# A change to a kernel

A Trainium2 kernel in raw Bass. Each change is traced through the code before it is run; then its result is given, and at the end why.

## The inputs

From the reference program:

~~~python
D_MODEL = 1024
BATCH = 1
SEQ = 512
DEPTH = 1
DEC_BATCH = 8
DEC_SEQ = 1
PAST_LEN = 2048
PAGE_SIZE = 128
MLA_HEADS = 8
MLA_NOPE = 64
MLA_ROPE = 32
MLA_V = 64
MLA_Q_RANK = 384
MLA_KV_RANK = 256
MLA_ROW = MLA_KV_RANK + MLA_ROPE
DSA_HEADS = 8
DSA_KV_HEADS = 2
DSA_HEAD_DIM = 64
DSA_GROUP = DSA_HEADS // DSA_KV_HEADS
IDX_HEADS = 8
IDX_DIM = 64
TOPK_MAX = 256
D_MIX = MLA_HEADS * MLA_V + DSA_HEADS * DSA_HEAD_DIM
N_BUCKETS = 32
MAX_DISTANCE = 128
ROPE_THETA = 10000.0
D_FF = ((8 * D_MODEL + 3 * 256 - 1) // (3 * 256)) * 256
Q_BLOCK = 128
EPS = 1e-6
IN_SPLITS = (MLA_Q_RANK, MLA_KV_RANK, MLA_ROPE,
             DSA_HEADS * DSA_HEAD_DIM, DSA_KV_HEADS * DSA_HEAD_DIM, DSA_KV_HEADS * DSA_HEAD_DIM,
             IDX_HEADS * IDX_DIM, IDX_DIM, IDX_HEADS)
D_IN = sum(IN_SPLITS)
MLA_SCALE = (MLA_NOPE + MLA_ROPE) ** -0.5
DSA_SCALE = DSA_HEAD_DIM ** -0.5
IDX_SCALE = (IDX_DIM * IDX_HEADS) ** -0.5
kernel_name = 'hymba_mla_dsa_adaln_decode_step'
~~~

The reference program's inputs, by name, type and shape:

~~~text
x_prompt: float32 [1, 512, 1024]
x_sample: float32 [8, 1, 1024]
c_prompt: float32 [1, 1024]
c_sample: float32 [8, 1024]
cache_mla: float32 [1, 160, 128, 288]
cache_kv: float32 [1, 160, 128, 2, 2, 64]
cache_idx: float32 [1, 160, 128, 64]
page_table: int32 [8, 16]
rel_bias: float32 [32, 8]
w_ada: float32 [1, 1024, 6144]
b_ada: float32 [1, 6144]
g_norm_mix: float32 [1, 1024]
g_norm_ffn: float32 [1, 1024]
w_in: float32 [1, 1024, 2024]
g_q_lat: float32 [1, 384]
w_uq: float32 [1, 384, 8, 96]
g_kv_lat: float32 [1, 256]
w_ukv: float32 [1, 256, 8, 128]
g_mla_q_nope: float32 [1, 64]
g_mla_q_rope: float32 [1, 32]
g_mla_k_nope: float32 [1, 64]
g_mla_k_rope: float32 [1, 32]
g_dsa_q: float32 [1, 64]
g_dsa_k: float32 [1, 64]
g_out: float32 [1, 1024]
w_out: float32 [1, 1024, 1024]
w_ffn_in: float32 [1, 1024, 5632]
w_ffn_out: float32 [1, 2816, 1024]
~~~

## The kernel

This version passes the check below. Parts that the changes do not touch are left out, as marked.

~~~python
from contextlib import ExitStack
import numpy as np
import concourse.bass as bass
from concourse import mybir
F32 = mybir.dt.float32
F32R = mybir.dt.float32r
I32 = mybir.dt.int32
ALU = mybir.AluOpType
ACT = mybir.ActivationFunctionType
AXX = mybir.AxisListType.X
RMAX = bass.bass_isa.ReduceOp.max
RADD = bass.bass_isa.ReduceOp.add
D, SEQ, NB, PAST, PAGE = 1024, 512, 8, 2048, 128
NPG = PAST // PAGE
H, NOPE, ROPE, VD = 8, 64, 32, 64
# ... lines 16 to 23 left out
T = SEQ + NB
HT = T // 2
KD = D // 128
# ... lines 27 to 33 left out
G_MIX, G_FFN, G_OUT, G_QL, G_KVL, G_Q, G_KN, G_KR, G_DQ, G_DK, N_GAIN = 0, 8, 16, 24, 27, 29, 30, 30, 31, 32, 33
def shape_constants():
    f = np.float32
    mats = np.zeros((6, 128, 128), f)
    mats[0] = np.eye(128)
    mats[1] = np.eye(128)[::-1]
    mats[2] = 1.0
    mats[3, :64, :64] = mats[3, 64:, 64:] = 1.0
    mats[4, :64, :64] = 1.0 / NOPE
    mats[4, 64:96, 64:96] = 1.0 / ROPE
    half = ROPE // 2
    for j in range(half):
        mats[5, 64 + half + j, 64 + j] = -1.0
        mats[5, 64 + j, 64 + half + j] = 1.0
# ... lines 48 to 66 left out
    sel = np.zeros((128, 192), f)
    sel[rows, ((rows // 8) % 2) * 32 + rows // 16] = 1.0
    sel[rows, 64 + rows % 8] = 1.0
    r64 = np.arange(64)
    sel[r64, 72 + r64 // 8] = 1.0
    sel[rows, 80] = rows % 8
    sel[rows, 96 + rows % 32] = 1.0
    sel_b = (np.arange(NB)[:, None] == (rows // 16)[None, :]).astype(f)
    return {"k_sel": sel, "k_selb": sel_b, "k_mats": mats.transpose(1, 0, 2).copy(), "k_rope": rope, "k_onehot": onehot,
# ... lines 76 to 86 left out
def build(nc, a, o):
    U = units()
    stack = ExitStack()
    with stack as ctx:
        place = {}
        def sb(name, shape, dt=F32):
            place[name] = (nc.sbuf_base + 31) // 32 * 32
            return ctx.enter_context(nc.sbuf_tensor(name, shape, dt))
# ... lines 95 to 97 left out
        def sem(name):
            if name not in sems:
                sems[name] = ctx.enter_context(nc.semaphore(name))
            return sems[name]
        xT = sb("xT", [128, KD, T])
        hT = sb("hT", [128, KD, T])
        wide = sb("wide", [128, 24, T])
        r1 = sb("r1", [128, 8320])
        qiz = sb("qiz", [128, 8, T])
        wring = sb("wring", [128, 5632])
# ... lines 108 to 112 left out
        tok = sb("tok", [128, 5, 608])
        msk = sb("msk", [128, 1152])
        wukv = sb("wukv", [128, 2, H * 128])
        rope = sb("rope", [QK, 2, T])
        mats = sb("mats", [128, 6, 128])
        modT = sb("modT", [128, 48, 9])
        amod = sb("amod", [128, 2, 8, 9])
        gT = sb("gT", [128, N_GAIN + 48])
# ... lines 121 to 124 left out
        psV = ctx.enter_context(nc.psum_tensor("psV", [128, 2, 2, 512], F32))
        ident, flip, ones = mats[:, 0, :], mats[:, 1, :], mats[:, 2, :]
        block64, block96, rot96 = mats[:, 3, :], mats[0:QK, 4, 0:QK], mats[0:QK, 5, 0:QK]
        qcat, kcat, qz = wide[:, 0:8, :], wide[:, 8:16, :], wide[:, 16:24, :]
        wflat = wide[:].rearrange("p a t -> p (a t)")
        xtok = hT[:].rearrange("p a t -> p (a t)")[:, 0:4096].rearrange("p (t d) -> p t d", t=4)
        xs9 = qiz[:].rearrange("p a t -> p (a t)")
        xsam, cin, csil, gin = xs9[0:8, 0:1024], xs9[0:9, 1024:2048], xs9[0:9, 2048:3072], xs9[0:N_GAIN + 48, 3072:3200]
        cT = r1[:, 8000:8256].rearrange("p (k c) -> p k c", k=8)
        apart = [wflat[:, 7768 + x * 256:8024 + x * 256] for x in range(2)]
        strip_sum = lambda: sel[:, 96:105]
        bT = gT[:, N_GAIN:N_GAIN + 48]
        sqx = r1[:, 0:KD * T].rearrange("p (k t) -> p k t", k=KD)
        sq = r1[:, 0:4 * T].rearrange("p (k t) -> p k t", k=4)
        raw = r1[:, 4 * T:6 * T].rearrange("p (k t) -> p k t", k=2)
        sd = r1[:, 8 * T:10 * T].rearrange("p (k t) -> p k t", k=2)
        wuq = r1[:, 10 * T:10 * T + 2304].rearrange("p (k n) -> p k n", k=3)
        qlatT = wflat[:, 8 * T:11 * T].rearrange("p (k t) -> p k t", k=3)
        rtmp = r1[:, 6 * T:7 * T]
# ... lines 144 to 146 left out
        A_SS = nA; nA += 1
# ... lines 148 to 192 left out
        rb = r1[:, 0:1024].rearrange("p (s n) -> p s n", s=2)
        vm = r1[:, 1024:3072].rearrange("p (t n) -> p t n", t=4)
        sS = r1[:, 3072:4608].rearrange("p (s n) -> p s n", s=3)
        sP = r1[:, 4608:6144].rearrange("p (s n) -> p s n", s=3)
        sPT = r1[:, 6144:7680].rearrange("p (s n) -> p s n", s=3)
        ohn, g8, rbias = r1[0:32, 3072:3456], r1[0:8, 3456:3840], r1[0:32, 3840:3848]
# ... lines 199 to 201 left out
        trev, toep = wring[:, 0:2048], wring[:, 2050:4098]
        by_sample = lambda x: wring[:, x * 136:(x + 1) * 136].rearrange("p (b s) -> p b s", b=NB)
        sct, key_i, key_hi, key_lo, above, equal, before = (by_sample(x) for x in range(7))
        as_int = lambda w: w.bitcast(I32)
        thr, cand, step_up, counts, room = (wring[:, 952 + 8 * x:960 + 8 * x] for x in range(5))
        ends = wring[:, 992:1008]
        earlier = wring[:, 1008:1136]
        totals = psA[:, 0, 1, :]
        ip = r1[:, 3848:5896].rearrange("p (s n) -> p s n", s=2)
        kiT = r1[:, 0:1024].rearrange("p (s n) -> p s n", s=2)
        irel = r1[:, 6144:7168]
        w1 = r1[:, 7168:8320]
        sel = sb("sel", [128, 192])
# ... lines 215 to 231 left out
        bm64, s64, ohf = r1[0:64, 0:2049], r1[0:64, 2049:4098], r1[0:32, 2049:4098]
        qs8 = r1[0:NB, 3072:3840]
        pgs = wflat[:, 0:9216].rearrange("p (s j n) -> p s j n", s=2, j=NPG)
        kx = [psV[:, x, :, 0:260] for x in range(2)]
        lps = [psA[:, x, 0, :] for x in range(2)]
        krps, ropeps, latp = psA[:, 0, 1, :], psA[:, 1, 1, 0:128], psA[:, 1, 1, 0:256]
        sq2 = [wring[:, 3072 + x * 512:3584 + x * 512] for x in range(2)]
        krow, krT, ropeS = wflat[:, 11264:11776], wring[:, 4096:4608], wring[:, 4608:4736]
# ... lines 240 to 242 left out
        pm32 = [r1[:, 6208 + x * 544:6752 + x * 544].rearrange("p (j h) -> p j h", h=32) for x in range(2)]
# ... lines 244 to 248 left out
        kdT = wring[:, 3072:4096].rearrange("p (s n) -> p s n", s=2)
        ptd = wring[:, 4096:5184].rearrange("p (j r) -> p j r", j=17)
        ptb = wring[:, 5184:5456].rearrange("p (s j h) -> p s j h", s=2, j=17)
        olb = r1[:, 4160:6208].rearrange("p (b r) -> p b r", b=NB)
        olT = wflat[:, 11776:11904].rearrange("p (k r) -> p k r", k=2)
        kvp = [w.rearrange("p (j n) -> p j n", j=NPG) for w in (qflat[:, 0:4096], wflat[:, 0:4096], wflat[:, 4608:8704])]
        V_ORDER = (6, 7, 5, 0, 1, 2, 3, 4)
        V_LOADS = [16 * n for n in (3, 3, 2, 4, 4, 3, 5, 5)]
        od = wflat[0:8, 9728:10752].rearrange("p (b n) -> p b n", b=NB)
        odT = wflat[:, 10752:10816].rearrange("p (b h) -> p b h", b=NB)
# ... lines 259 to 266 left out
        r1_r, wring_r = rounded("r1", [128, 8320]), rounded("wring", [128, 5632])
        hT_r, qiz_r, wide_r = rounded("hT", [128, KD, T]), rounded("qiz", [128, 8, T]), rounded("wide", [128, 24, T])
        wide_flat_r = wide_r[:].rearrange("p a t -> p (a t)")
        tok_r, wukv_r = rounded("tok", [128, 5 * 608]), rounded("wukv", [128, 2 * H * 128])
# ... lines 271 to 275 left out
        msk_r = rounded("msk", [128, 1152])
        winraw = [wring[:, s * 1024:(s + 1) * 1024] for s in range(4)]
        winlow = [wring_r[:, s * 1024:(s + 1) * 1024] for s in range(4)]
        winhigh = [wring_r[:, 4096:5120], msk_r[:, 0:1024]]
        wraw = [wring[:, s * 1024:(s + 1) * 1024] for s in range(SPLIT)]
        wlow = [wring_r[:, s * 1024:(s + 1) * 1024] for s in range(SPLIT)]
        whigh = [r1_r[:, 5200 + s * 1024:6224 + s * 1024] for s in range(3)] + [wring_r[:, 4096:5120]]
        WD = KF // 2 * 128
        draw = [wring[:, s * WD:(s + 1) * WD] for s in range(SPLIT)]
        dlow = [wring_r[:, s * WD:(s + 1) * WD] for s in range(SPLIT)]
        qizflat_r = qiz_r[:].rearrange("p a t -> p (a t)")
        dhigh = [qizflat_r[:, 0:WD], qizflat_r[:, WD:2 * WD], r1_r[:, 5200:5200 + WD], r1_r[:, 5200 + WD:5200 + 2 * WD]]
        xhigh, xlow = qiz_r, hT_r
        alow = wide_r
        ahigh = ([r1_r[:, k * T:(k + 1) * T] for k in range(8)] + [wide_r[:, 22 + k, :] for k in range(2)] +
                 [tok_r[:, k * T:(k + 1) * T] for k in range(5)] + [wukv_r[:, k * T:(k + 1) * T] for k in range(3)] +
                 [latT_r[:, k, :] for k in range(2)] + [kT_r[:], vT_r[:]])
        pieces = lambda w: w.rearrange("p (k n) -> p k n", n=128)
        sa = lambda n: psA[:, n % 2]
# ... lines 295 to 303 stand in the diff
        kr_spread, tokens_stored = sem("kr_spread"), sem("tokens_stored")
        sq_written = sem("sq_written")
        idx_acc, bias_loaded, bias_out, trev_loaded, toep_done = sem("idx_acc"), sem("bias_loaded"), sem("bias_out"), sem("trev_loaded"), sem("toep_done")
        mask_done, stats_ready, exp_done, p_ready, pv_done, o_free = (sem(x) for x in ("mask_done", "stats_ready", "exp_done", "p_ready", "pv_done", "o_free"))
        mixed, sq2_written, x_new, h2_scaled, h2_done = (sem(x) for x in ("mixed", "sq2_written", "x_new", "h2_scaled", "h2_done"))
        y_stored = [sem(f"y_stored{s}") for s in range(2)]
        ptab_loaded, qs_gained, w1_ready, irel_ready, wz_ready, pn_ready = (sem(x) for x in (
            "ptab_loaded", "qs_gained", "w1_ready", "irel_ready", "wz_ready", "pn_ready"))
        far_loaded, mask_out, mask_back, top_done, bm_ready = (sem(x) for x in ("far_loaded", "mask_out", "mask_back", "top_done", "bm_ready"))
        idx_pages = [sem(f"idx_pages{x}") for x in range(2)]
        mla_pages = [sem(f"mla_pages{x}") for x in range(2)]
        kv_rows = [sem(f"kv_rows{x}") for x in range(3)]
        lat_turned, lat_high, lat_split, kx_full, kx_squared, kx_dotted, page_sums, ss_ready = (sem(x) for x in (
            "lat_turned", "lat_high", "lat_split", "kx_full", "kx_squared", "kx_dotted", "page_sums", "ss_ready"))
        kr_packed, kr_turned, kr_taken, rope_full, rope_taken, rope_read = (sem(x) for x in (
            "kr_packed", "kr_turned", "kr_taken", "rope_full", "rope_taken", "rope_read"))
        aq_rounded, aq_done, qrope_zero, qrope_done, tab_high, tab_done, tab_q, ssn_ready, ssn_root = (sem(x) for x in (
            "aq_rounded", "aq_done", "qrope_zero", "qrope_done", "tab_high", "tab_done", "tab_q", "ssn_ready", "ssn_root"))
        smax, gmax, shifted, p_exp, psum_ready, gsum, pm_ready = (sem(x) for x in ("smax", "gmax", "shifted", "p_exp", "psum_ready", "gsum", "pm_ready"))
        lat_pv, lat_out, s64_ready, p64_exp, p64_ready, ptb_ready, d_pv, d_out = (sem(x) for x in (
            "lat_pv", "lat_out", "s64_ready", "p64_exp", "p64_ready", "ptb_ready", "d_pv", "d_out"))
        rows_ready = sem("rows_ready")
        new_score, new_in, cnt_ready, cnt_total = (sem(x) for x in ("new_score", "new_in", "cnt_ready", "cnt_total"))
        totals_read = sem("totals_read")
        STEPS = 32
        mix_s, neg_set, new_sums = sem("mix_s"), sem("neg_set"), sem("new_sums")
        tail_w = [sem(f"tail_w{s}") for s in range(4)]
        down_w = [sem(f"down_w{s}") for s in range(4)]
        down_used, w_high, w_split, x_high, x_split, a_high, a_split = (sem(x) for x in ("down_used", "w_high", "w_split", "x_high", "x_split", "a_high", "a_split"))
        in_high, in_split, h_high, h_split = (sem(x) for x in ("in_high", "in_split", "h_high", "h_split"))
        normed = [i for i in range(len(U)) if kind(U[i][0]) in NORMED]
        roped = [i for i in range(len(U)) if kind(U[i][0]) in ROPED]
        UI = {U[i][0]: i for i in range(len(U))}
        def gain_col(name, t):
            k = kind(name)
# ... lines 339 to 370 stand in the diff
            sp.dma_start(selb[:], a["k_selb"]).then_inc(const_loaded, 16)
            sp.dma_start(onlyc[:], a["k_only"]).then_inc(const_loaded, 16)
            for r in range(8):
                sp.dma_start(ptab[r:128:8, :], bass.AP(a["page_table"].tensor, 0, [[1, NPG], [NPG, NB]]),
# ... lines 375 to 381 stand in the diff
                name = U[i][0]
                k = kind(name)
                j = int(name[-1]) if name[-1].isdigit() else 0
                if k == "q":
                    parts = [(0, C_Q + j * 64, 64), (64, C_Q + (j + 4) * 64, 64)]
                elif k == "kidx":
                    parts = [(0, C_KI, 64), (64, C_KI, 64)]
                elif k == "widx":
                    parts = [(0, C_WI, 8), (8, 0, 120)]
                else:
                    c = {"qlat": t * 128, "v": C_V, "kvlat": C_KV + t * 128, "krope": C_KR - 64, "k": C_K,
                         "qi": C_QI + j * 128}[k]
                    parts = [(0, c, 128)]
# ... lines 395 to 405 stand in the diff
            sp.dma_start(rbias, a["rel_bias"]).then_inc(bias_loaded, 16)
            sp.wait_ge(v_free, V_BIAS + 1)
            sp.dma_start(bias_rows, g8).then_inc(bias_out, 16)
            sp.wait_ge(bias_out, 16)
            sp.dma_start(trev.rearrange("p (h n) -> p h n", h=H),
                         bass.AP(bias_rows.tensor, 0, [[1, 128], [384, 8], [1, 256]])).then_inc(trev_loaded, 16)
            sp_decode(sp)
            sp_tail(sp)
        class Link:
            def __init__(self, v):
                self.v, self.n = v, 0
            def __call__(self, ins):
                self.n += 1
                ins.then_inc(dve_chain, 1)
                self.v.wait_ge(dve_chain, self.n)
        def sp_decode(sp):
            sp.wait_ge(new_score, 1)
            sp.dma_start(sct[127:128, :, NPG:NPG + 1], small[0:NB, 32:33], allow_slow_non_contiguous=True).then_inc(new_in, 16)
            sp.wait_ge(top_done, 1)
# ... lines 425 to 470 left out
                sp.wait_ge(a_free, A_Y + t + 1)
                dst = o["y_p"][0, t * 128:(t + 1) * 128, :] if t < 4 else o["y_s"][:, 0, :]
                sp.dma_start(dst, yt[0:w, t % 2, :]).then_inc(y_stored[t % 2], 16)
            sp.wait_ge(y_stored[0], 48)
            sp.wait_ge(y_stored[1], 32)
        def win_count(n):
            c = 0
            for m in range(n % 4, n + 1, 4):
                k = kind(U[win_tiles[m][0]][0])
                c += 4 if k in ("q", "kidx", "widx") else 2
            return 16 * c
        def pe_program(pe):
            def sumsq(job, src, need, count):
                if job >= 2:
                    pe.wait_ge(a_free, job - 1)
                pe.wait_ge(need, count)
                for hf in range(2):
                    for k in range(KD):
# ... lines 489 to 495 stand in the diff
                out = sa(n).rearrange("p b n -> p (b n)")
                if j < 4:
                    for k in range(KD):
                        mm = pe.transpose(out[:, k * 128:(k + 1) * 128], xtok[:, j, k * 128:(k + 1) * 128], ident)
                elif j == 4:
                    for k in range(KD):
                        mm = pe.transpose(out[:, k * 8:k * 8 + 8], xsam[:, k * 128:(k + 1) * 128], ident[0:8, 0:8])
                elif j == 5:
                    pe.wait_ge(c_silu, 1)
# ... lines 505 to 535 stand in the diff
                if i < len(U):
                    name, nt, rows = U[i]
                    k = kind(name)
                    j = int(name[-1]) if name[-1].isdigit() else 0
                    for t in range(nt):
                        n = A_proj[i][t]
                        pe.wait_ge(a_free, n - 1)
                        if i < 15:
                            pe.wait_ge(in_split, wn + 1)
                            high, low = pieces(winhigh[wn % 2]), pieces(winlow[wn % 4])
                            wn += 1
                            for kk in range(KD):
                                if wn == 1:
                                    pe.wait_ge(h_split, kk + 2)
                                for w, x in ((high, hT_hi), (high, hT_lo), (low, hT_hi)):
                                    for hf in range(2):
                                        mm = pe.matmul(sa(n)[:, hf, 0:HT], w[:, kk, :], x[:, kk, hf * HT:(hf + 1) * HT],
                                                       start=(kk == 0 and w is high and x is hT_hi), stop=(kk == KD - 1 and w is low),
                                                       skip_group_check=True)
# ... lines 555 to 559 left out
                        else:
                            pe.wait_ge(norm_done, normed.index(UI["kvlat"]) + 1)
                            src, nk = latT, 2
                            lhs = lambda kk: wukv[:, kk, j * 128:j * 128 + 64]
# ... lines 564 to 625 left out
            for t in range(4):
                n = A_VM + t
                pe.wait_ge(a_free, n - 1)
                for k in range(2):
                    mm = pe.matmul(sa(n)[:, 0, :], latT[:, k, t * 128:(t + 1) * 128],
                                   wukv[:, k, :].rearrange("p (h d) -> p h d", h=H)[:, :, 64:128], start=(k == 0), stop=(k == 1))
# ... lines 632 to 645 left out
            for h in range(H):
                mm = pe.transpose(sa(n)[0:NB, h // 4, (h % 4) * QK:(h % 4 + 1) * QK], qcat[0:QK, h, SEQ:T], ident[0:QK, 0:QK])
            mm.then_inc(a_full, 1)
            for k in range(2):
                pe.wait_ge(a_free, A_UT + k - 1)
                out = sa(A_UT + k).rearrange("p b n -> p (b n)")
                for h in range(H):
                    mm = pe.transpose(out[:, h * 128:(h + 1) * 128], wukv[:, k, h * 128:(h + 1) * 128], ident)
                mm.then_inc(a_full, 1)
            n = A_AQ
            pe.wait_ge(a_free, n)
            for k in range(2):
                for h in range(H):
                    c = (k * 8 + h) * 8
                    mm = pe.matmul(sa(n)[:, 0, c:c + 8], ukT[:, k, h * 128:(h + 1) * 128], qcat[0:64, h, SEQ:T], start=True, stop=True,
                                   skip_group_check=True)
            mm.then_inc(a_full, 1)
            pe.wait_ge(v_free, V_KN - 1)
            for k in range(2):
# ... lines 665 to 671 stand in the diff
            pe.wait_ge(pn_ready, 1)
            for h in range(H):
                mm = pe.matmul(sv(V_WC + 1)[0:NB, 0, h:h + 1], irel[:, h * 8:h * 8 + 8], ones[:, 0:1], start=True, stop=True,
                               skip_group_check=True)
            mm.then_inc(v_full, 1)
            pe.wait_ge(w1_ready, 5)
            def idx_product(n):
                b, g = divmod(n, 2)
                pe.wait_ge(a_free, A_IP + n + 1)
                return pe.matmul(sv(V_IS)[:, g, :], w1[:, b * 128:(b + 1) * 128], kiT[:, n % 2, :], start=(b == 0), stop=(b == 7),
                                 skip_group_check=True)
            for x in range(17):
                if x < 16:
                    b, g = divmod(x, 2)
                    pe.wait_ge(idx_pages[b % 2], 16 * (b // 2 + 1))
                    pe.wait_ge(a_free, A_IP + x - 1)
                    for y in range(4):
                        c = g * 512 + y * 128
                        mm = pe.transpose(sa(A_IP + x)[:, 0, y * 128:(y + 1) * 128], ip[:, b % 2, c:c + 128], ident)
# ... lines 691 to 704 left out
            for u in range(-1, NA + 2):
# ... lines 706 to 722 left out
                if u >= 2:
# ... lines 724 to 728 left out
                    for kt in range(qt + 1):
                        vv = vm[:, kt, h * 64:(h + 1) * 64] if g == 0 else tok[:, kt, 416 + (h // 4) * 64:480 + (h // 4) * 64]
                        mm = pe.matmul(psV[p0:p0 + 64, pair % 2, 1, 0:128], vv, sPT[:, (u - 2) % 3, kt * 128:(kt + 1) * 128],
# ... lines 732 to 738 left out
        def pe_decode(pe):
# ... lines 740 to 782 left out
            def weigh(b):
                pe.wait_ge(pm_ready, b + 1)
                pe.wait_ge(rope_taken, min(b + 2, NB))
                for j in range(NPG + 1):
                    rows = pgs[:, b % 2, j, 0:KVR] if j < NPG else tok[:, 4, 0:KVR]
# ... lines 788 to 811 left out
            for k in range(2):
                for b in range(NB):
                    c = k * 64 + b * 8
                    mm = pe.matmul(sa(n)[:, 0, c:c + 8], olb[:, b, k * 128:(k + 1) * 128], sel[:, 64:72], start=True, stop=True,
# ... lines 816 to 819 left out
            for h in range(H):
                for k in range(2):
                    mm = pe.matmul(sv(V_OV)[(h % 2) * 64:(h % 2) * 64 + 64, 0, (h // 2) * 8:(h // 2) * 8 + 8],
                                   wukv[:, k, h * 128 + 64:(h + 1) * 128], olT[:, k, :].rearrange("p (b h) -> p h b", b=NB)[:, h, :],
# ... lines 824 to 871 left out
            for t in range(NB):
# ... lines 873 to 877 left out
                for j in range(NPG):
                    pe.matmul(psV[0:8, par, 1, 0:128], ptb[:, par, j, :], kvp[t % 3][:, j, 128:256], start=(j == 0), stop=False, skip_group_check=True)
                pe.matmul(psV[0:8, par, 1, 0:128], ptb[0:NB, par, NPG, :], tok[0:NB, 4, 416:544], start=False, stop=True,
# ... lines 881 to 887 left out
        def pe_tail(pe):
            for g in range(2):
# ... lines 890 to 892 left out
                for hf in range(2):
                    for k in range(4):
                        mm = pe.matmul(sa(n)[:, hf, 0:HT], ones, sqx[:, 4 * g + k, hf * HT:(hf + 1) * HT], start=(k == 0), stop=(k == 3))
                mm.then_inc(a_full, 1)
            def passes(low, high, src, out, k0=0, nk=KD, last=KD, need=None):
# ... lines 898 to 918 left out
            for hf in range(2):
                for k in range(KD):
                    mm = pe.matmul(sa(n)[:, hf, 0:HT], ones, sqx[:, k, hf * HT:(hf + 1) * HT], start=(k == 0), stop=(k == KD - 1))
# ... lines 922 to 943 left out
                        pe.wait_ge(v_free, i * 2 + (V_DN + m - 1))
                    passes(pieces(dlow[s]), pieces(dhigh[s]), down, sv(V_DN + m), half * (KF // 2), KF // 2, KF,
                           need if m == 0 else None).then_inc((down_used, v_full)[half], 1)
            down_turn(0, (a_split, 1, 0))
            with pe.Fori(1, 4) as i:
                down_turn(i)
            pe.wait_ge(x_new, 16)
            for t in range(5):
                n, w = A_Y + t, (128 if t < 4 else NB)
                pe.wait_ge(a_free, n - 1)
                out = sa(n).rearrange("p b n -> p (b n)")
                for k in range(KD):
                    mm = pe.transpose(out[0:w, k * 128:(k + 1) * 128], xT[:, k, t * 128:t * 128 + w], ident)
                mm.then_inc(a_full, 1)
        SQ, s = {}, 0
        for i in normed:
            SQ[i] = s
            s += U[i][1]
# ... lines 962 to 968 stand in the diff
                act.wait_ge(a_full, n + 1)
                src = sa(n).rearrange("p b n -> p (b n)")
                if j < 4:
                    dst, src = xT[:, :, j * 128:(j + 1) * 128], src.rearrange("p (k n) -> p k n", k=KD)
                elif j == 4:
                    dst, src = xT[:, :, SEQ:T], src[:, 0:64].rearrange("p (k n) -> p k n", k=KD)
                elif j == 5:
                    dst, src = cT[:, :, 0:9], src[:, 0:72].rearrange("p (k n) -> p k n", k=KD)
                else:
                    dst, src = gT[:], src[:, 0:N_GAIN + 48]
                A(dst, src, ACT.Identity).then_inc(a_free, 1)
            act.wait_ge(a_free, A_XT[4] + 1)
            for k in range(KD):
                A(sqx[:, k, :], xT[:, k, :], ACT.Square).then_inc(sq_written, 1)
            act.wait_ge(eps_set, 1)
            act.wait_ge(a_full, A_SS + 1)
            A(halves(sd[:, 0, :]), sa(A_SS)[:, :, 0:HT], ACT.Sqrt, scale=1.0 / D, bias=epsc[:]).then_inc(a_free, 1)
            act.wait_ge(hT_done, 1)
            A(hT_hi[:, :, SEQ:T], hT[:, :, SEQ:T], ACT.Identity).then_inc(h_high, 1)
            for k in range(KD):
                act.wait_ge(hT_scaled, k + 1)
                A(hT_hi[:, k, 0:SEQ], hT[:, k, 0:SEQ], ACT.Identity, bias=modT[:, k, 0:1]).then_inc(h_high, 1)
            act.wait_ge(zeroed, 2)
            def win_high(n):
                act.wait_ge(win_w[n % 4], win_count(n))
                if n >= 2:
                    pi, pt = win_tiles[n - 2]
                    act.wait_ge(a_full, A_proj[pi][pt] + 1)
                A(winhigh[n % 2], winraw[n % 4], ACT.Identity).then_inc(in_high, 1)
            win_high(0)
            win_high(1)
            wn = 0
            for i in range(len(U) + 1):
                if i < len(U):
                    name, nt, rows = U[i]
                    k = kind(name)
# ... lines 1005 to 1015 stand in the diff
                            m = normed.index(i)
                            if k == "qlat":
                                dst = qlatT[:, t, :]
                            elif k == "kvlat":
                                dst = latT[:, t, :]
                            else:
                                if m >= 2:
                                    act.wait_ge(norm_done, m - 1)
                                dst = raw[0:rows, m % 2, :]
                            A(halves(dst), src, ACT.Identity).then_inc(a_free, 1)
                        elif k == "qi":
                            A(halves(qiz[0:64, 2 * j, :]), src[0:64], ACT.Identity)
                            A(halves(qiz[64:128, 2 * j + 1, :]), src[64:128], ACT.Identity).then_inc(a_free, 1)
                        else:
                            dst = {"v": vT[:], "kidx": kidxT[:], "widx": widxT}[k]
                            A(halves(dst), src, ACT.Identity).then_inc(a_free, 1)
                if i - 1 in A_norm:
                    name, nt, rows = U[i - 1]
# ... lines 1034 to 1041 left out
            for t in range(5):
# ... lines 1043 to 1045 left out
                A(tok[0:w, t, 0:256], sa(n)[0:w, 0, 0:256], ACT.Identity)
                A(tok[0:w, t, 256:288], sa(n)[0:w, 0, 256 + 64:256 + 96], ACT.Identity)
                A(tok[0:w, t, 288:608], sa(n)[0:w, 1, 0:320], ACT.Identity).then_inc(a_free, 1)
# ... lines 1049 to 1079 left out
            for u in range(NA + 2):
# ... lines 1081 to 1094 left out
                if u >= 3 and u % 2 == 1:
# ... lines 1096 to 1098 left out
                    A(mixT[:, 4 * g + h // 2, qt * 128:(qt + 1) * 128], psV[:, pair % 2, 1, 0:128], ACT.Identity).then_inc(o_free, 1)
            act_decode(act)
            act_tail(act)
        def act_decode(act):
# ... lines 1103 to 1176 left out
            for t, b in enumerate(V_ORDER):
                act.wait_ge(d_pv, t + 1)
                A(od[:, b, :], psV[0:8, t % 2, 1, 0:128], ACT.Identity).then_inc(d_out, 1)
            act.wait_ge(a_full, A_OD + 1)
            A(odT.rearrange("p b h -> p (b h)"), sa(A_OD)[:, 0, 0:64], ACT.Identity).then_inc(a_free, 1)
        def act_tail(act):
# ... lines 1183 to 1185 left out
            for k in range(KD):
                A(sqx[:, k, :], mixT[:, k, :], ACT.Square).then_inc(sq2_written, 1)
# ... lines 1188 to 1191 left out
            for k in range(KD):
                A(sqx[:, k, :], xT[:, k, :], ACT.Square).then_inc(sq2_written, 1)
            act.wait_ge(a_full, A_SS2 + 1)
            A(halves(sd[:, 0, :]), sa(A_SS2)[:, :, 0:HT], ACT.Sqrt, scale=1.0 / D, bias=epsc[:]).then_inc(a_free, 1)
            for k in range(KD):
# ... lines 1197 to 1210 left out
                    act.wait_ge(y_stored[t % 2], 16 * (t // 2))
                A(yt[0:w, t % 2, :], sa(n)[0:w].rearrange("p b n -> p (b n)"), ACT.Identity).then_inc(a_free, 1)
        def dve_program(v):
            link = Link(v)
            v.memset(gin, 0.0)
            v.memset(epsc[:], EPS).then_inc(eps_set, 1)
            v.memset(cT, 0.0).then_inc(c_zeroed, 1)
            def ada_sums(c):
                v.wait_ge(ada_full, c + 1)
                v.tensor_copy(apart[c % 2], psV[:, 1, c % 2, 0:256]).then_inc(ada_part, 1)
            def ada_bias(c):
                v.wait_ge(ada_sum, c + 1)
                v.tensor_tensor(modT[:, 2 * c:2 * c + 2, :], psV[:, 1, c % 2, 256:274].rearrange("p (m c) -> p m c", m=2),
                                bT[:, 2 * c:2 * c + 2].unsqueeze(2).broadcast_to([128, 2, 9]), ALU.add).then_inc(ada_done, 1)
            def mod_gain(w, sc, done):
                v.wait_ge(ada_done, done)
                link(v.scalar_tensor_tensor(amod[:, w], modT[:, sc:sc + 8, :], 1.0,
                                            gT[:, w * 8:w * 8 + 8].unsqueeze(2).broadcast_to([128, 8, 9]), ALU.add, ALU.mult))
# ... lines 1229 to 1239 stand in the diff
            v.wait_ge(zeroed, 2)
            def win_low(n):
                v.wait_ge(in_high, n + 1)
                v.tensor_tensor(winlow[n % 4], winraw[n % 4], winhigh[n % 2].bitcast(F32), ALU.subtract).then_inc(in_split, 1)
            win_low(0)
            wn = 0
            for i in range(len(U) + 2):
                if i < 15:
                    for t in range(U[i][1]):
                        wn += 1
                        if wn < len(win_tiles):
                            win_low(wn)
                        if 3 <= wn <= 18:
                            ada_sums(wn + 5)
                        if 4 <= wn <= 18:
                            ada_bias(wn + 4)
                if i == 14:
                    ada_bias(23)
# ... lines 1258 to 1315 left out
            v.memset(qrope[:], 0.0).then_inc(qrope_zero, 1)
            v.wait_ge(qrope_zero, 1)
            v.wait_ge(rope_done, len(roped))
            for x in range(4):
                ins = v.tensor_copy(qrope[32 * x:32 * x + 32].rearrange("p b (s h) -> p s h b", s=4)[:, x], qcat[64:96, :, SEQ:T])
            ins.then_inc(qrope_done, 1)
            v.wait_ge(ptab_loaded, 128)
            v.tensor_scalar(rows_of[:], ptab[:], 8.0, sel[:, 80:81], ALU.mult, ALU.add).then_inc(rows_ready, 1)
            link(v.memset(w1, 0.0))
            v.memset(ptd[:, NPG, :], 0.0)
            v.wait_ge(norm_done, len(normed))
            v.tensor_scalar(qcat[0:64, :, SEQ:T], qcat[0:64, :, SEQ:T], gT[0:64, G_KN:G_KN + 1], None, ALU.mult).then_inc(qs_gained, 1)
            w1v = w1.rearrange("p (b x) -> p b x", x=144)
            for p0, c in ((0, 0), (64, 8)):
                for odd in range(2):
                    v.tensor_copy(w1v[p0:p0 + 64, :, c + odd:c + 8:2],
                                  qiz[odd * 64:odd * 64 + 64, odd:8:2, SEQ:T].rearrange("p h b -> p b h")).then_inc(w1_ready, 1)
            link(v.tensor_copy(qd[:].rearrange("p (b h) -> p b h", b=NB), qz[:, :, SEQ:T].rearrange("p h b -> p b h")))
            link(v.memset(qdz[:], 0.0))
# ... lines 1335 to 1341 stand in the diff
            v.wait_ge(v_free, V_WC + 1)
            v.tensor_scalar(wz[:], sel[:, 0:64], small[:, 8:9], None, ALU.mult).then_inc(wz_ready, 1)
            v.tensor_tensor(irel[:, 0:64].rearrange("p (h b) -> p h b", h=H), qiz[:, :, SEQ:T],
                            kidxT[:, SEQ:T].unsqueeze(1).broadcast_to([128, H, NB]), ALU.mult).then_inc(pn_ready, 1)
            v.wait_ge(v_full, V_WC + 2)
            v.tensor_scalar(small[0:NB, 16:24], sv(V_WC + 1)[0:NB, 0, 0:8], 0.0, None, ALU.max).then_inc(v_free, 1)
            v.wait_ge(v_free, V_WC + 2)
            link(v.tensor_tensor_reduce(small[0:NB, 24:32], small[0:NB, 16:24], wtok[0:NB, 4, :], 1.0, 0.0, ALU.mult, ALU.add,
                                        small[0:NB, 32:33]))
            v.memset(sct[:, :, NPG:NPG + 1], TAKEN).then_inc(new_score, 1)
            v.wait_ge(new_sums, 1)
            v.tensor_reduce(ssnew[:], heads(pnsq), AXX, ALU.add).then_inc(ssn_ready, 1)
            v.wait_ge(a_free, A_QS + 1)
            q8 = heads(qs8)
            link(v.tensor_tensor(newp, heads(knew), q8[:, :, 0:NOPE], ALU.mult))
            link(v.tensor_reduce(snew, newp, AXX, ALU.add))
            link(v.tensor_tensor(newp[:, :, 0:ROPE], tok[0:NB, 4, KVR:ROW].unsqueeze(1).broadcast_to([NB, H, ROPE]), q8[:, :, NOPE:QK], ALU.mult))
            link(v.tensor_reduce(rnew, newp[:, :, 0:ROPE], AXX, ALU.add))
            v.wait_ge(ssn_root, 1)
# ... lines 1361 to 1466 left out
        def dve_decode(v, link):
            G = NB * NPG
            def table(x):
                w = wukv[:].rearrange("p k (h d) -> p (k h) d", h=H)[:, :, 0:NOPE].rearrange("p (g h) d -> p g h d", g=4)
# ... lines 1471 to 1545 left out
            v.tensor_tensor_reduce(small[0:64, 0:8], sv(V_SN)[0:64, 0, 0:8], sel[0:64, 72:80], 1.0, 0.0, ALU.mult, ALU.add,
# ... lines 1547 to 1554 left out
            v.tensor_scalar(small[0:64, 0:8], sel[0:64, 72:80], s64[:, PAST:PAST + 1], None, ALU.mult).then_inc(p64_ready, 1)
# ... lines 1556 to 1636 left out
        def modulate(v, link, w):
            v.wait_ge(a_free, (A_SS, A_SS2)[w] + 1)
# ... lines 1639 to 1649 left out
            for k in range(KD + 1):
                if k < KD:
# ... lines 1652 to 1657 left out
        def pool_program(g):
            g.memset(tok[:, 4, :], 0.0).then_inc(zeroed, 1)
# ... lines 1660 to 1662 left out
            for t in range(5):
# ... lines 1664 to 1670 left out
                for (c0, c1), dst in zip(((0, 288), (288, 544), (544, 608)), outs):
                    g.dma_start(dst, tok[0:w, t, c0:c1]).then_inc(tokens_stored, 16)
# ... lines 1673 to 1734 left out
_INS = ["x_prompt", "x_sample", "c_prompt", "c_sample", "cache_mla", "cache_kv", "cache_idx", "page_table",
        "rel_bias", "w_ada", "b_ada", "g_norm_mix", "g_norm_ffn", "w_in", "g_q_lat", "w_uq", "g_kv_lat", "w_ukv",
# ... lines 1737 to 1752 left out
~~~

## The check

Each version is built for the chip and then run in the instruction-level simulator with its race detector on. The run must end, and the outputs must be finite and agree with the reference within bounds. A version can fail by a data race, a semaphore race, a deadlock, NaN or inf, wrong values, a read of memory that it has not written, or a refusal by the build. The simulator fills memory that was never written with NaN and refuses most reads of bytes that still belong to an earlier tile. The race detector takes semaphore waits and drains, with what follows from them, as order. Queue order serves between TensorE's matmuls and transposes, except in the row-tile case below; on another engine it does not order a compute instruction's write after an earlier compute instruction's read, whatever the distance. It also counts as data races, when nothing orders them, two engines on one PSUM bank and 32-partition quadrant, reads included; two matmuls from different row tiles of one tiling mode into one bank and quadrant; and two Pool instructions in which different Q7 cores both read or both write the same 16 partitions, the cores being counted from each operand's start partition. A wait on an engine's compute instruction covers its earlier compute instructions. Most reads of SBUF or PSUM bytes last written under another tensor's name are refused, padding included.

## Change 1, to the kernel above

~~~diff
--- before.py
+++ after.py
@@ -295,9 +295,12 @@
         sv = lambda n: psV[:, n % 2]
         a_full, a_free, v_full, v_free = sem("a_full"), sem("a_free"), sem("v_full"), sem("v_free")
         in_loaded, const_loaded, wres_loaded = sem("in_loaded"), sem("const_loaded"), sem("wres_loaded")
+        gain_loaded, sel_loaded = sem("gain_loaded"), sem("sel_loaded")
         ada_full, ada_part, ada_sum, ada_done, c_zeroed, ada_first = (sem(x) for x in ("ada_full", "ada_part", "ada_sum", "ada_done", "c_zeroed", "ada_first"))
-        ada_w = [sem(f"ada_w{s}") for s in range(4)]
-        aslot = lambda s: (wflat[:, 5720:7768], tok[:].rearrange("p a n -> p (a n)")[:, 0:2048])[s].rearrange("p (k n) -> p k n", k=KD)
+        ada_w = [sem(f"ada_w{s}") for s in range(8)]
+        ada_at = [wring[:, 0:2048], wring[:, 2048:4096], wflat[:, 0:2048], wflat[:, 2048:4096], r1[:, 5200:7248],
+                  wukv[:].rearrange("p k n -> p (k n)"), wflat[:, 5720:7768], tok[:].rearrange("p a n -> p (a n)")[:, 0:2048]]
+        aslot = lambda c: ada_at[c if c < 8 else 6 + c % 2].rearrange("p (k n) -> p k n", k=KD)
         win_w = [sem(f"win_w{s}") for s in range(4)]
         c_silu, eps_set, amod_done, hT_scaled, hT_done = sem("c_silu"), sem("eps_set"), sem("amod_done"), sem("hT_scaled"), sem("hT_done")
         zeroed, norm_done, rope_done, dve_chain, act_chain = sem("zeroed"), sem("norm_done"), sem("rope_done"), sem("dve_chain"), sem("act_chain")
@@ -339,32 +342,33 @@
             c = {"qlat": G_QL + t, "kvlat": G_KVL + t, "krope": G_KR, "q": G_DQ, "k": G_DK, "qc": G_Q, "kn": G_KN}[k]
             return c
         def sp_program(sp):
+            sp.dma_start(mats[:], a["k_mats"]).then_inc(in_loaded, 16)
             for t in range(4):
                 sp.dma_start(xtok[:, t, :], a["x_prompt"][0, t * 128:(t + 1) * 128, :]).then_inc(in_loaded, 16)
             sp.dma_start(xsam, a["x_sample"][:, 0, :]).then_inc(in_loaded, 16)
             sp.dma_start(cin[0:1, :], a["c_prompt"]).then_inc(in_loaded, 16)
             sp.dma_start(cin[1:9, :], a["c_sample"]).then_inc(in_loaded, 16)
+            wada = a["w_ada"][0].rearrange("(k p) n -> p k n", p=128)
+            def ada_load(c):
+                if c >= 8:
+                    sp.wait_ge(ada_full, c - 1)
+                sp.dma_start(aslot(c), wada[:, :, c * 256:(c + 1) * 256]).then_inc(ada_w[c if c < 8 else 6 + c % 2], 16)
+            ada_load(0)
+            ada_load(1)
             sp.wait_ge(eps_set, 1)
             row = lambda name: a[name].rearrange("l (k n) -> (l k) n", n=128)
             for c, name, n in ((G_MIX, "g_norm_mix", 8), (G_FFN, "g_norm_ffn", 8), (G_OUT, "g_out", 8),
                                (G_QL, "g_q_lat", 3), (G_KVL, "g_kv_lat", 2)):
-                sp.dma_start(gin[c:c + n, :], row(name)).then_inc(in_loaded, 16)
+                sp.dma_start(gin[c:c + n, :], row(name)).then_inc(gain_loaded, 16)
             for c, o0, name in ((G_Q, 0, "g_mla_q_nope"), (G_Q, 64, "g_mla_q_rope"), (G_KN, 0, "g_mla_k_nope"),
                                 (G_KN, 64, "g_mla_k_rope"), (G_DQ, 0, "g_dsa_q"), (G_DQ, 64, "g_dsa_q"),
                                 (G_DK, 0, "g_dsa_k"), (G_DK, 64, "g_dsa_k")):
                 n = a[name].shape[1]
-                sp.dma_start(gin[c:c + 1, o0:o0 + n], a[name]).then_inc(in_loaded, 16)
-            sp.dma_start(gin[N_GAIN:N_GAIN + 48, :], row("b_ada")).then_inc(in_loaded, 16)
-            sp.dma_start(mats[:], a["k_mats"]).then_inc(in_loaded, 16)
-            wada = a["w_ada"][0].rearrange("(k p) n -> p k n", p=128)
-            def ada_load(c):
-                if c >= 2:
-                    sp.wait_ge(ada_full, c - 1)
-                sp.dma_start(aslot(c % 2), wada[:, :, c * 256:(c + 1) * 256]).then_inc(ada_w[c % 2], 16)
-            for c in range(2):
-                ada_load(c)
-            sp.dma_start(sel[:], a["k_sel"]).then_inc(const_loaded, 16)
-            for c in range(2, 8):
+                sp.dma_start(gin[c:c + 1, o0:o0 + n], a[name]).then_inc(gain_loaded, 16)
+            sp.dma_start(gin[N_GAIN:N_GAIN + 48, :], row("b_ada")).then_inc(gain_loaded, 16)
+            ada_load(2)
+            sp.dma_start(sel[:], a["k_sel"]).then_inc(sel_loaded, 16)
+            for c in range(3, 8):
                 ada_load(c)
             sp.dma_start(rope[:], a["k_rope"]).then_inc(const_loaded, 16)
             sp.dma_start(cext[:], a["k_cext"]).then_inc(const_loaded, 16)
@@ -375,7 +379,9 @@
                              allow_slow_non_contiguous=True).then_inc(ptab_loaded, 16)
             win = a["w_in"][0].rearrange("(k p) n -> p k n", p=128)
             for n, (i, t) in enumerate(win_tiles):
-                if n >= 4:
+                if n < 4:
+                    sp.wait_ge(ada_full, n // 2 + 1)
+                else:
                     pi, pt = win_tiles[n - 4]
                     sp.wait_ge(a_full, A_proj[pi][pt] + 1)
                 dst = wring[:, (n % 4) * 1024:(n % 4 + 1) * 1024].rearrange("p (k n) -> p k n", k=KD)
@@ -395,11 +401,13 @@
                 for d0, c0, w in parts:
                     for kk in range(0, KD, 4):
                         sp.dma_start(dst[:, kk:kk + 4, d0:d0 + w], win[:, kk:kk + 4, c0:c0 + w]).then_inc(win_w[n % 4], 16)
-                if n == 3:
+                if n == 5:
                     sp.dma_start(wuq, a["w_uq"][0].rearrange("(k p) h d -> p k (h d)", p=128)).then_inc(wres_loaded, 16)
                     sp.dma_start(wukv[:], a["w_ukv"][0].rearrange("(k p) h d -> p k (h d)", p=128)).then_inc(wres_loaded, 16)
-                if n < 16:
-                    ada_load(8 + n)
+                if n >= 4:
+                    ada_load(n + 4)
+            for c in range(22, 24):
+                ada_load(c)
             sp.wait_ge(norm_done, len(normed))
             sp.wait_ge(a_free, A_WT + 1)
             sp.dma_start(ohn, a["k_onehot"][:, 0:384]).then_inc(bias_loaded, 16)
@@ -489,7 +497,7 @@
                         mm = pe.matmul(sa(job)[:, hf, 0:HT], ones, src[:, k, hf * HT:(hf + 1) * HT],
                                        start=(k == 0), stop=(k == KD - 1))
                 mm.then_inc(a_full, 1)
-            pe.wait_ge(in_loaded, 16 * 22)
+            pe.wait_ge(in_loaded, 16 * 8)
             for j, n in enumerate(A_XT):
                 if n >= 2:
                     pe.wait_ge(a_free, n - 1)
@@ -505,31 +513,33 @@
                     for k in range(KD):
                         mm = pe.transpose(out[:, k * 9:k * 9 + 9], csil[:, k * 128:(k + 1) * 128], ident[0:9, 0:9])
                 else:
+                    pe.wait_ge(gain_loaded, 16 * 14)
                     mm = pe.transpose(out[:, 0:N_GAIN + 48], gin, ident[0:N_GAIN + 48, 0:N_GAIN + 48])
                 mm.then_inc(a_full, 1)
             pe.wait_ge(a_free, A_XT[5] + 1)
             def ada_chunk(c):
-                pe.wait_ge(ada_w[c % 2], 16 * (c // 2 + 1))
+                pe.wait_ge(ada_w[c if c < 8 else 6 + c % 2], 16 if c < 8 else 16 * (c // 2 - 2))
                 if c >= 2:
                     pe.wait_ge(ada_done, c - 1)
-                w, out = aslot(c % 2), psV[:, 1, c % 2, 0:256]
+                w, out = aslot(c), psV[:, 1, c % 2, 0:256]
                 for k in range(KD):
                     q = 32 * (k % 4)
                     mm = pe.matmul(out[q:q + 32], cT[:, k, :], w[:, k, :], start=(k < 4), stop=(k >= 4), skip_group_check=True)
                 mm.then_inc(ada_full, 1)
             def ada_turn(c):
                 if c == 0:
-                    pe.wait_ge(const_loaded, 16)
+                    pe.wait_ge(sel_loaded, 16)
                 pe.wait_ge(ada_part, c + 1)
                 for x in range(2):
                     mm = pe.matmul(psV[:, 1, c % 2, 256 + x * 9:265 + x * 9], apart[c % 2][:, x * 128:(x + 1) * 128], strip_sum(),
                                    start=True, stop=True, skip_group_check=True)
                 mm.then_inc(ada_sum, 1)
-            sumsq(A_SS, sqx, sq_written, 8)
             for c in range(8):
                 ada_chunk(c)
                 if c >= 1:
                     ada_turn(c - 1)
+                if c == 4:
+                    sumsq(A_SS, sqx, sq_written, 8)
             ada_turn(7)
             wn = 0
             for i in range(len(U) + 2):
@@ -665,7 +675,7 @@
                 mm = pe.matmul(sv(V_KN)[0:NB, 0, :], latT[:, k, SEQ:T],
                                wukv[:, k, :].rearrange("p (h d) -> p h d", h=H)[:, :, 0:64], start=(k == 0), stop=(k == 1))
             mm.then_inc(v_full, 1)
-            pe.wait_ge(const_loaded, 80)
+            pe.wait_ge(const_loaded, 64)
             pe.wait_ge(v_free, V_WC - 1)
             pe.matmul(sv(V_WC)[:, 0, 0:8], selb[:], wtok[0:NB, 4, :], start=True, stop=True).then_inc(v_full, 1)
             pe.wait_ge(v_free, V_WC)
@@ -962,7 +972,7 @@
         widxT = r1[0:8, 7 * T:8 * T]
         def act_program(act):
             A = nc.scalar.activation
-            act.wait_ge(in_loaded, 16 * 22)
+            act.wait_ge(in_loaded, 16 * 8)
             act.wait_ge(c_zeroed, 1)
             A(csil, cin, ACT.Silu).then_inc(c_silu, 1)
             for j, n in enumerate(A_XT):
@@ -1005,11 +1015,11 @@
                     j = int(name[-1]) if name[-1].isdigit() else 0
                     for t in range(nt):
                         n = A_proj[i][t]
-                        act.wait_ge(a_full, n + 1)
                         if i < 15:
                             wn += 1
                             if 2 <= wn < len(win_tiles):
                                 win_high(wn)
+                        act.wait_ge(a_full, n + 1)
                         src = sa(n)[0:rows, :, 0:HT]
                         if k in NORMED:
                             A(halves(sq[0:rows, (SQ[i] + t) % 4, :]), src, ACT.Square)
@@ -1229,11 +1239,11 @@
             v.wait_ge(a_free, A_XT[6] + 1)
             for c in range(8):
                 ada_sums(c)
-                if c == 1:
+                if c >= 1:
+                    ada_bias(c - 1)
+                if c == 6:
                     v.wait_ge(a_free, A_SS + 1)
                     link(v.reciprocal(sd[:, 0, :], sd[:, 0, :]))
-                if c >= 1:
-                    ada_bias(c - 1)
             ada_bias(7)
             mod_gain(0, 8, 8)
             modulate(v, link, 0)
@@ -1335,7 +1345,7 @@
             v.tensor_copy(qdz[:].rearrange("p (b x) -> p b x", x=72)[:, :, 0:8], qd[:].rearrange("p (b h) -> p b h", b=NB)).then_inc(w1_ready, 1)
             v.wait_ge(v_full, V_KN + 1)
             v.tensor_copy(knew, sv(V_KN)[0:NB, 0, :]).then_inc(v_free, 1)
-            v.wait_ge(const_loaded, 80)
+            v.wait_ge(const_loaded, 64)
             v.wait_ge(v_full, V_WC + 1)
             v.tensor_tensor_reduce(small[:, 0:8], sv(V_WC)[:, 0, 0:8], sel[:, 64:72], 1.0, 0.0, ALU.mult, ALU.add,
                                    small[:, 8:9]).then_inc(v_free, 1)
~~~

### Trace

1. Hunks in order.
- Semaphores: adds `gain_loaded` and `sel_loaded`; `ada_w` grows from 2 to 8; `ada_at` gives 8 slots in wring, wide, r1, wukv and tok.
- `sp_program`: mats goes first; `ada_load(0)`, `(1)` precede the gains; gains move to `gain_loaded` and sel to `sel_loaded`.
- Win loop on SP: tiles 0 to 3 wait on `ada_full`.
- Same loop: the wuq/wukv loads move from n==3 to n==5; chunk loads become `ada_load(n + 4)` for n>=4, then 22 and 23.
- PE: `in_loaded` 16*8; a `gain_loaded` wait; new ada_w counts; `sumsq(A_SS…)` moves inside the chunk loop.
- PE `const_loaded` 80 becomes 64.
- ACT: `in_loaded` 16*8; `win_high(wn)` moves ahead of `act.wait_ge(a_full, n + 1)`.
- DVE: the reciprocal moves from c==1 to c==6, after `ada_bias`; `const_loaded` 80 becomes 64.

2. Totals of the split semaphores. `in_loaded`: mats 1, xtok 4, xsam 1, cin 2, total 8, so 128 is the full count. `gain_loaded`: 5 + 8 + 1 = 14, equal to the wait. `sel_loaded`: 1 DMA. `const_loaded`: rope, cext, selb, onlyc = 4, so 64 is the full count. Does a left-out line still wait for 80? That cannot be seen. Both printed waits of 80 were changed.

3. Who needs gin, mats and sel? The j==6 transpose reads gin after `pe.wait_ge(gain_loaded, 16 * 14)`. The DVE memset of gin precedes `eps_set`, which SP waits for before the gain DMAs, so the memset bytes are ordered as well. mats is within the 8. ACT's first read is `cin`, also within the 8. sel is read by `ada_turn(0)` after `sel_loaded`. DVE reads sel later, after `ada_sum` increments by PE instructions that follow PE's sel wait, so the order carries over.

4. Slot sizes and overlaps. Each slot is 8*256 = 2048 columns. wukv is 2*1024 = 2048, which fits. r1 5200:7248 sits above sd (4160:5200) and below cT (8000:8256); sqx is 0:4160. wring 0:4096 lies below winhigh[0] at 4096:5120. wflat 0:4096 lies inside qcat (0:4160); slot 6 at 5720:7768 ends where apart begins (7768). tok 0:2048 is clear of `tok[:, 4, :]`, which begins at 2432, so Pool's memset does not touch it. Reads and DMA writes use the same names (wring, wide, r1, wukv, tok), so no alias read arises.

5. Does anything write the new slots before their chunks are read? The printed early writers are the memsets of gin (in qiz), epsc and cT, sqx, sd, and xT/gT. None overlaps. hT_hi, whose place is left out, is written after `hT_done`; that follows `ada_done` 8, hence all eight chunks. The second `zeroed` writer is on left-out lines and cannot be judged.

6. Reuse of wring by win tiles. n=0,1 wait `ada_full` 1 and write columns 0:2048, which chunk 0 held. n=2,3 wait 2 and write 2048:4096, which chunk 1 held. `mm.then_inc(ada_full, 1)` sits on the chunk's last matmul and covers the earlier ones. Ordered.

7. Reuse of r1 and wukv. At n==5 SP has waited for `a_full` of tile 1, a PE instruction after chunks 4 and 5 (`ada_chunk` 0 to 7 precede the unit loop). wuq takes r1 5200:7504. That write follows the read. wukv's first printed use is in units past 15, still behind `wres_loaded` on unchanged lines.

8. ada_w counts. c=0..7 wait for 16 on their own semaphores. c=8: semaphore 6, 16*(4-2) = 32, the second load there. c=9: semaphore 7, 32. c=15: 16*5 = 80, after loads 7,9,11,13,15, five of them. c=22: 16*9 = 144, loads 6,8,…,22, nine. Each reload waits `ada_full >= c-1`: c=8 needs 7, so chunk 6 is done; c=23 needs 22, so chunk 21 is done. One DMA per semaphore is in flight.

9. Is every chunk loaded once? Tiles: qlat 3, kvlat 2, krope 1, q 4, k 1, v 1, kidx 1, widx 1, qi 4 = 18. n=4..17 gives c=8..21, then 22 and 23. Complete.

10. Can later loading deadlock? SP step n needs tile n-4, then chunk n+2, then loads chunk n+4. DVE takes `ada_sums(wn + 5)`, so chunk 8 goes with wn=3, tile index 2. PE's exact place is left out; taking it to match DVE, chunk c goes with tile c-6. Its load at step c-4 needs tile c-8 and chunk c-2, both earlier on PE. First: step 4 needs tile 0 and chunk 6. Middle: chunk 15 loads at step 11, needing tile 7 and chunk 13, and is used at tile 9. Last: chunk 23 needs chunk 21 and step 17's tile 13, and is used at tile 17. No cycle.

11. `win_high` ahead of the evacuation. At ACT tile t (index), it calls win_high(t+1), which waits for load t+1 and `a_full` of tile t-1, a tile ACT has already evacuated. Load t+1 needs tile t-3 and, from step t, chunk t+2 (near tile t-4). PE tile t needs in_split t+1, from win_high(t) one iteration earlier. Nothing waits on tile t's evacuation. Buffer (t+1)%2 was last read by tile t-1, and the same wait covers it. DVE's winlow read of that buffer preceded tile t-1 through `in_split`.

12. The moved sumsq. PE at c==4 has issued turn(3), then waits for `sq_written` 8, which ACT reaches without any ada result. DVE at c==6 waits `a_free` A_SS+1; it has already run ada_sums(6) and ada_bias(5), so PE's chunk 7 (`ada_done` 6) and turn(6) (`ada_part` 7) are free. Sqrt on ACT follows `a_full`. No cycle. sd is read by `modulate` after the `link` wait.

13. PSUM in psV half 1. Chunk c+2 writes bank c%2 after `ada_done` c+1, that is after DVE's ada_bias(c); turn(c) waits for `ada_part` c+1. sumsq uses psA, so the PE writes do not meet DVE's reads of psV. Swapping the reciprocal with ada_bias changes no bank order. The four column strips of a chunk stay one row tile each.

14. Weighing. Nothing printed fails. The remaining doubt is in left-out waits on `const_loaded` or `in_loaded` and left-out early writers of wide, r1 or wukv. The riskiest new access is the win DMA over wring 0:4096 where chunks 0 and 1 lie; `sp.wait_ge(ada_full, n // 2 + 1)` closes it. The forecast is a pass.

Verdict before the run: it passes the check (chance of passing: 82 in 100).

### Result

The version passed the check.

## Why change 1 passed

A near version failed with a semaphore race:

~~~text
SemaphoreRace: PE (I-426) waits for semaphore $105 const_loaded >= 16, which can be met by SP (I-89) (incremented it to 16) and also by SP (I-98) (incremented it to 80): on hardware the wait may pass after either.
~~~

From that version to this one:

~~~diff
--- before.py
+++ after.py
@@ -296,5 +296,5 @@
         a_full, a_free, v_full, v_free = sem("a_full"), sem("a_free"), sem("v_full"), sem("v_free")
         in_loaded, const_loaded, wres_loaded = sem("in_loaded"), sem("const_loaded"), sem("wres_loaded")
-        gain_loaded = sem("gain_loaded")
+        gain_loaded, sel_loaded = sem("gain_loaded"), sem("sel_loaded")
         ada_full, ada_part, ada_sum, ada_done, c_zeroed, ada_first = (sem(x) for x in ("ada_full", "ada_part", "ada_sum", "ada_done", "c_zeroed", "ada_first"))
         ada_w = [sem(f"ada_w{s}") for s in range(8)]
@@ -368,5 +368,5 @@
             sp.dma_start(gin[N_GAIN:N_GAIN + 48, :], row("b_ada")).then_inc(gain_loaded, 16)
             ada_load(2)
-            sp.dma_start(sel[:], a["k_sel"]).then_inc(const_loaded, 16)
+            sp.dma_start(sel[:], a["k_sel"]).then_inc(sel_loaded, 16)
             for c in range(3, 8):
                 ada_load(c)
@@ -529,5 +529,5 @@
             def ada_turn(c):
                 if c == 0:
-                    pe.wait_ge(const_loaded, 16)
+                    pe.wait_ge(sel_loaded, 16)
                 pe.wait_ge(ada_part, c + 1)
                 for x in range(2):
@@ -676,5 +676,5 @@
                                wukv[:, k, :].rearrange("p (h d) -> p h d", h=H)[:, :, 0:64], start=(k == 0), stop=(k == 1))
             mm.then_inc(v_full, 1)
-            pe.wait_ge(const_loaded, 80)
+            pe.wait_ge(const_loaded, 64)
             pe.wait_ge(v_free, V_WC - 1)
             pe.matmul(sv(V_WC)[:, 0, 0:8], selb[:], wtok[0:NB, 4, :], start=True, stop=True).then_inc(v_full, 1)
@@ -1346,5 +1346,5 @@
             v.wait_ge(v_full, V_KN + 1)
             v.tensor_copy(knew, sv(V_KN)[0:NB, 0, :]).then_inc(v_free, 1)
-            v.wait_ge(const_loaded, 80)
+            v.wait_ge(const_loaded, 64)
             v.wait_ge(v_full, V_WC + 1)
             v.tensor_tensor_reduce(small[:, 0:8], sv(V_WC)[:, 0, 0:8], sel[:, 64:72], 1.0, 0.0, ALU.mult, ALU.add,
~~~

The easiest place to break was the wait in `ada_turn(0)`. In the old kernel `const_loaded` served `sel` and the four constants after it, yet PE waited for 16. That held because the loads for c = 2 to 7 stood between them, each behind `sp.wait_ge(ada_full, c - 1)`. The last needed `ada_full` 6, which PE reaches only after its wait for `sel`.

The change gives chunks 0 to 7 slots of their own, and `if c >= 8:` removes those waits. Nothing then holds `rope`, `cext`, `selb` and `onlyc` back.

The near version kept `sel` on `const_loaded`. Its message says the wait for 16 can be met by SP I-89 (to 16) and also by I-98 (to 80): likely the `sel` load and the last constant load. The rule is in that message, and the Trainium skill's DMA page agrees: DMA completion is not in issue order, and DMAs sharing one semaphore can fill each other's count.

This version puts `sel` on `sel_loaded`, with `pe.wait_ge(sel_loaded, 16)` as that semaphore's full count. The two printed `const_loaded` waits become 64, the full count of the four remaining loads.

On a chip. No chip run of this version is shown, and a pass in the simulator leaves that open.

The trace in hindsight. Forecast right; steps 2 and 3 decided it by full counts and the `sel` wait, but never noted that the `ada_full` waits separating `sel` from the later constants were removed. Step 1: "`ada_w` grows from 2 to 8" is false: the old list had 4 semaphores, of which the printed lines used two; nothing rests on it. Step 5: "The printed early writers are the memsets of gin" and the rest of its list omits `csil` (qiz 2048:3072) and `apart` (wflat 7768:8280); neither overlaps a slot. Step 11: "Nothing waits on tile t's evacuation" is false: PE's `pe.wait_ge(a_free, n - 1)` makes a later projection tile wait for it; no cycle follows. Steps 2, 5, 7 (its wait on `wres_loaded` is not printed) and 10 rested partly on left-out lines; step 10 guessed PE's chunk placement. The pass settles, for the simulator, those doubts: other `const_loaded` waits, early writers and deadlock.

To carry over. When a change removes waits between DMA loads that share a semaphore, check every wait for less than the full count: a later load's increments may now meet it, so the early load needs its own semaphore, or the wait the full count, unless those increments are ordered after the wait or after the increments that it counts.
